# A change to a kernel

A Trainium2 kernel in raw Bass. Each change is traced through the code before it is run; then its result is given, and at the end why.

## The inputs

From the reference program:

~~~python
D_MODEL = 1024
BATCH = 1
SEQ = 512
DEPTH = 1
PLE_DIM = 256
MIX_WIDTH = D_MODEL
ATTN_WIDTH = MIX_WIDTH // 2
CONV_WIDTH = MIX_WIDTH - ATTN_WIDTH
V_DIM = 64
NOPE_DIM = 64
ROPE_DIM = 32
N_ATTN_HEADS = ATTN_WIDTH // V_DIM
Q_RANK = D_MODEL // 4
KV_RANK = D_MODEL // 4
N_CONV_GROUPS = 8
CONV_K = 3
IN_COLS = Q_RANK + KV_RANK + ROPE_DIM + 3 * CONV_WIDTH
D_FF = ((8 * D_MODEL // 3 + 255) // 256) * 256
ROPE_THETA = 10000.0
Q_BLOCK = 128
EPS = 1e-6
DEPTH_2 = 2
CHUNK = 64
N_MIXERS = 2
RET_HEADS = 4
RET_DK = D_MODEL // RET_HEADS
RET_DV = 2 * RET_DK
RET_QK = RET_HEADS * RET_DK
RET_VW = RET_HEADS * RET_DV
ROPE_BASE = 10000.0
ATT_HEADS = 16
ATT_DH = D_MODEL // ATT_HEADS
PAST_CHUNKS = 8
BAND_PAST = PAST_CHUNKS * CHUNK
BAND = (PAST_CHUNKS + 1) * CHUNK
MAX_REL = 256
REL_TABLE = MAX_REL + CHUNK
D_FF_2 = 4 * D_MODEL
_drawn_inputs = setup_inputs
def setup_inputs(seed=0):
    out = dict(first_inputs(seed))
    for name, value in second_inputs(seed + 1).items():
        if name != "x":
            out[name + "_2"] = value
    return out
def setup_inputs(seed=0):
    import zlib
    import numpy as np
    out = dict(_drawn_inputs(seed))
    spreads = {}
    factors = {'ple_norm': 3.065,
     'mix_norm_g_2': 4.024,
     'ret_gn_g_2': 8.0,
     'att_rel_bias_2': 8.0,
     'mlp_norm_g_2': 3.259}
    for name, (base, spread) in spreads.items():
        noise = np.random.default_rng([zlib.crc32(name.encode()), seed]).standard_normal(out[name].shape)
        drawn = base * np.exp(spread * noise) if base else spread * noise
        out[name] = __import__('jax').numpy.asarray(drawn.astype(out[name].dtype))
    for name, factor in factors.items():
        out[name] = (out[name] * factor).astype(out[name].dtype)
    return out
~~~

## The kernel

This version passes the check below. Parts that the changes do not touch are left out, as marked.

~~~python
from contextlib import ExitStack
import concourse.bass as bass
from concourse import mybir
F32 = mybir.dt.float32
F32R = mybir.dt.float32r
I32 = mybir.dt.int32
ALU = mybir.AluOpType
ACT = mybir.ActivationFunctionType
P = 128
S = 512
D = 1024
KD = D // P
CH = 2048
EPS = 1e-6
MASKED = -3.0e38
FMIN = -3.4028235e38
# ... lines 17 to 22 left out
ROPE = 32
CONV = 512
H1 = 8
NOPE = 64
DQ = NOPE + ROPE
# ... lines 28 to 33 left out
H2 = 16
# ... lines 35 to 49 left out
    def __init__(self, prev, groups, iters=1):
        self.chunks, self.groups, self.iters = len(groups), sum(groups), iters
        self.upto = [sum(groups[:j]) for j in range(len(groups) + 1)]
        self.pair = ((self.groups + 1) // 2, self.groups // 2)
        self.prev = prev
        if prev is None:
            self.chunk0, self.group0, self.pair0 = 0, 0, (0, 0)
        else:
            self.chunk0 = prev.chunk0 + prev.chunks * prev.iters
            self.group0 = prev.group0 + prev.groups * prev.iters
            self.pair0 = tuple(prev.pair0[p] + prev.pair[p] * prev.iters for p in (0, 1))
        assert iters == 1 or self.chunks % 2 == 0
    def chunk(self, j, i=0):
        return Chunk(self, j, i)
    def group(self, pos, i=0):
        return Group(self, pos, i)
class Chunk:
    def __init__(self, ph, j, i):
        self.slot = (ph.chunk0 + j) % 2
        self.number = ph.chunk0 + j + i * ph.chunks
        self.loads = ((ph.chunk0 + j) // 2 + 1) * 16 + i * (ph.chunks // 2 * 16)
        self.early = isinstance(self.number, int) and self.number < 2
        if j >= 2:
            self.two_before = ph.group0 + i * ph.groups + ph.upto[j - 1]
        elif j == 1 and not self.early:
            self.two_before = ph.group0 + i * ph.groups
        elif not self.early:
            p = ph.prev
            self.two_before = ph.group0 - (p.upto[-1] - p.upto[-2])
class Group:
    def __init__(self, ph, pos, i):
        self.pair = pos % 2
        self.done = ph.group0 + pos + 1 + i * ph.groups
        self.empty = (ph.pair0[self.pair] + pos // 2) * 2 + i * (2 * ph.pair[self.pair])
        self.virgin = isinstance(self.empty, int) and self.empty == 0
    def bank(self, m):
        return 2 * self.pair + m
    def freed(self, m):
        return self.empty + m + 1
MIX = Phase(None, [1] * 8)
UKV = Phase(MIX, [4])
UQ = Phase(UKV, [4])
# ... lines 92 to 95 left out
GATE = Phase(FFN_LAST, [1] * 4)
RET = Phase(GATE, [1, 1, 1, 1, 1, 1, 2, 2], RH)
# ... lines 98 to 103 stand in the diff
    def __init__(self, prev, n, split):
        self.n, self.split = n, split
        self.index = prev.index + 1 if prev else 0
        self.sq0 = prev.sq0 + prev.n if prev else 0
        self.acc0 = prev.acc0 + prev.n - 1 if prev else 0
        self.out0 = prev.out0 + prev.split if prev else 0
# ... lines 110 to 119 left out
N_MLPA = Norm(N_RET, 8, 8)
N_ATT = Norm(N_MLPA, 8, 8)
N_MLPB = Norm(N_ATT, 8, 8)
N_FINAL = Norm(N_MLPB, 8, 0)
SEMAPHORES = """x_in0 x_in1 p_in rows0_in rows_in pos_in ident_in freq_in kr_in mask_in ext_in ext_out bias_in0
# ... lines 125 to 128 left out
 conv_u conv conv_out kv_hi q_rope qr_hi qr_lo q_nope_hi q_rope_in q_rope_lo_in
 att_s att_mx att_nmx att_exp att_rs att_p att_t att_hi att_lo att_pv att_ohi att_o ext_built mask_set
# ... lines 131 to 136 stand in the diff
    with ExitStack() as ctx:
        def sb(name, shape, dt=F32):
# ... lines 139 to 141 left out
        pair_free = [s["pair_free0"], s["pair_free1"]]
        x = sb("x", [P, KD, S])
        o_at = nc.sbuf_base
        o_buf = sb("o_buf", [P, 8, S])
        probs_t = nc.alloc_sbuf_tensor_at("probs_t", (P, 8, S), F32R, offset=o_at)
        hn_hi = sb("hn_hi", [P, KD, S], F32R)
        hn_lo = sb("hn_lo", [P, KD, S], F32R)
        hid_at = nc.sbuf_base
        hid_hi = sb("hid_hi", [P, 16, S], F32R)
        hid_lo = sb("hid_lo", [P, 16, S], F32R)
# ... lines 152 to 154 left out
        w_hi = sb("w_hi", [P, 2, CH], F32R)
        w_lo = sb("w_lo", [P, 2, CH], F32R)
        scr = sb("scr", [P, 6, S])
        tab = sb("tab", [P, 2, S])
        aux = sb("aux", [P, 4, S])
# ... lines 160 to 166 stand in the diff
        rstd = sb("rstd", [P, S])
        ps = ctx.enter_context(nc.psum_tensor("ps", [P, 8, S], F32))
        ssq, sq, tmp, r_bc = scr[:, 0, :], scr[:, 1:3, :], scr[:, 3:5, :], scr[:, 5, :]
        sflat = scr[:, :, :].rearrange("p a b -> p (a b)")
        mx, nmx, sm, rs, r_col = (small[:, n, :] for n in range(5))
# ... lines 172 to 203 left out
        S_OFF = [0, 128, 384, 768]
        Q_ORDER = ((3, 1), (2, 3), (0, 3), (1, 4))
        K_ORDER = ((0, 1), (1, 3), (3, 3), (2, 4))
        Q1_HI = [hn_hi[0:DQ, h, :] for h in range(H1)]
        Q1_LO = [hn_lo[0:DQ, h, :] for h in range(H1)]
# ... lines 209 to 258 stand in the diff
        def ret_v(ap, j, d):
# ... lines 260 to 262 left out
        def _(sp):
            def load(c, src, k):
                if not c.early:
                    sp.wait_ge(s["w_lo_ready"], c.number - 1)
                cols = src.shape[-1]
                dst = raw[:, c.slot, 0:k * cols].rearrange("p (k c) -> p k c", k=k)
                sp.dma_start(dst, src).then_inc(raw_ready[c.slot], 16)
# ... lines 270 to 345 left out
            a_in = T["att_w_in_2"][0].rearrange("(k p) (t g c) -> t g p k c", p=P, t=3, c=256)
# ... lines 347 to 353 stand in the diff
                        .then_inc(s[f"bias_in{n % 4}"], 16)
            for j, (kind, g) in enumerate(ATT_ORDER):
                load(ATT.chunk(j), a_out[g] if kind == "o" else a_in["qkv".index(kind), g], 2 if kind == "o" else KD)
                if j == 1:
                    sp.wait_ge(s["ext_out"], 16)
# ... lines 359 to 368 stand in the diff
                cols = slice(half * D // 2, half * D // 2 + D // 2)
                sp.dma_start(out[0, :, cols].rearrange("(t p) c -> p t c", p=P), xt[:, :, cols])\
                    .then_inc(s["out_done"], 16)
            sp.wait_ge(s["out_done"], 32)
        @block.gpsimd
        def _(pool):
# ... lines 375 to 386 left out
            def lo(number, slot):
# ... lines 388 to 410 left out
        def _(pe):
            def chunk_ready(c):
                pe.wait_ge(s["w_lo_ready"], c.number + 1)
            def three(o, hi, lo, rhs_hi, rhs_lo, start, stop):
                pe.matmul(o, hi, rhs_hi, start=start, stop=False, skip_group_check=True)
                pe.matmul(o, hi, rhs_lo, start=False, stop=False, skip_group_check=True)
                return pe.matmul(o, lo, rhs_hi, start=False, stop=stop, skip_group_check=True)
            def group_empty(g):
                if not g.virgin:
                    pe.wait_ge(pair_free[g.pair], g.empty)
# ... lines 421 to 435 left out
            def normed(norm):
                return lambda k: pe.wait_ge(s["norm_lo"], norm.out0 + k + 1)
# ... lines 438 to 494 left out
            hi = w_hi[:, c.slot, :].rearrange("p (k t c) -> p k t c", k=2, t=2)
            lo = w_lo[:, c.slot, :].rearrange("p (k t c) -> p k t c", k=2, t=2)
            pe.wait_ge(s["norm_lo"], N_KV.out0 + 2)
            for n in range(2):
                g = UKV.group(n)
                group_empty(g)
                for m in range(2):
                    heads = slice((2 * n + m) * P, (2 * n + m) * P + P)
# ... lines 503 to 517 left out
            hi = w_hi[:, c.slot, :].rearrange("p (k c) -> p k c", k=2)
            lo = w_lo[:, c.slot, :].rearrange("p (k c) -> p k c", k=2)
            pe.wait_ge(s["norm_lo"], N_Q.out0 + 2)
            for n, tiles in enumerate(((4, 6), (5, 7), (0, 1), (2, 3))):
                g = UQ.group(n)
                group_empty(g)
                for m, tile in enumerate(tiles):
                    at = slice(tile * P, tile * P + P)
                    for k in range(2):
                        ins = three(ps[:, g.bank(m), :], hi[:, k, at], lo[:, k, at],
                                    hid_hi[:, k, :], hid_lo[:, k, :], k == 0, k == 1)
                ins.then_inc(s["group_done"], 1)
# ... lines 530 to 574 stand in the diff
                        scores(a, h + 2)
                    values(a, h)
                    if h + 1 < a.heads:
                        transposes(a, h + 1)
            for n in (2, 3):
                pe.wait_ge(pair_free[n % 2], UKV.group(n).freed(1))
# ... lines 581 to 583 left out
            for n in (2, 3):
                pe.wait_ge(pair_free[n % 2], UQ.group(n).freed(1))
# ... lines 586 to 599 left out
            pt = aux[:, 2:4, :].rearrange("p a (b c) -> p (a b) c", b=2)
# ... lines 601 to 700 left out
            def mlp(ph, norm, base):
                def body(i, first=False):
# ... lines 703 to 708 left out
                    for m in range(4):
                        chunk_ready(ph.chunk(4 + m, i))
                        product(ph.chunk(4 + m, i), ph.group(4 + m, i), 8, 256, 0, hid_hi, hid_lo,
                                (lambda k: pe.wait_ge(s["mlp_lo"], base + i * 8 + k + 1)) if m == 0 else None)
                body(0, first=True)
# ... lines 714 to 760 stand in the diff
                pe.wait_ge(s["fin_tmp"], f + 1)
# ... lines 762 to 765 left out
        def _(act):
            def split(c):
                act.wait_ge(raw_ready[c.slot], c.loads)
                if not c.early:
                    act.wait_ge(s["group_done"], c.two_before)
                act.activation(w_hi[:, c.slot, :], raw[:, c.slot, :], ACT.Copy).then_inc(s["w_hi_ready"], 1)
            def group_ready(g):
                act.wait_ge(s["group_done"], g.done)
# ... lines 774 to 889 left out
            for r in range(2):
                act.wait_ge(s["q_rope"], r + 1)
                act.activation(hid_hi[:, 2 + r, :], tmp[:, r, :], ACT.Copy).then_inc(s["qr_hi"], 1)
            for h in range(H1):
                g = UQ.group(2 + h // 4)
                group_ready(g)
                act.activation(hn_hi[0:NOPE, h, :], ps[64 * (h % 2):64 * (h % 2) + 64, g.bank(h % 4 // 2), :],
                               ACT.Copy).then_inc(s["q_nope_hi"], 1)
# ... lines 898 to 920 stand in the diff
                prob_hi(a, 0)
                for h in range(a.heads):
                    empty_out(a, h)
                    if h + 1 < a.heads:
                        prob_hi(a, h + 1)
                    if h + 2 < a.heads:
                        exps(a, h + 2)
# ... lines 928 to 930 left out
            act.wait_ge(s["att_o"], H1)
# ... lines 932 to 1040 left out
            def tokens_hi(g, slot, sem):
                group_ready(g)
                for t in range(4):
                    half = slice((t % 2) * 256, (t % 2) * 256 + 256)
                    act.activation(hid_hi[:, slot + t // 2, half], ps[:, g.bank(t // 2), half], ACT.Copy,
                                   scale=r_col[:, t:t + 1]).then_inc(sem, 1)
# ... lines 1047 to 1104 left out
            def mlp(ph, norm, base, next_norm, next_gain):
# ... lines 1106 to 1131 left out
                for m in range(4):
# ... lines 1133 to 1137 left out
                    for t in range(2):
                        act.wait_ge(pair_free[g.pair], g.freed(t))
# ... lines 1140 to 1143 left out
                        split(following)
            gained_x(N_MLPA, [RET.group(n, RH - 1) for n in range(6, 10)], "mlp_norm_g_2", 0, MLP_A.chunk(1))
# ... lines 1146 to 1158 stand in the diff
            act.wait_ge(s["col_r"], 2)
            split(ATT.chunk(2))
            take(0)
# ... lines 1162 to 1177 stand in the diff
            for f in range(KD):
                act.wait_ge(s["fin_t"], f + 1)
# ... lines 1180 to 1183 left out
        def _(dve):
            def sums(norm, t, squares=sq):
# ... lines 1186 to 1188 left out
                dve.tensor_tensor(ssq, ssq, squares[:, t % 2, :], ALU.add).then_inc(s["norm_acc"], 1)
# ... lines 1190 to 1214 left out
            def tokens_lo(g, slot, sem, before):
                for t in range(4):
                    half = slice((t % 2) * 256, (t % 2) * 256 + 256)
                    dve.wait_ge(sem, before + t // 2 * 2 + 2)
                    ins = dve.scalar_tensor_tensor(hid_lo[:, slot + t // 2, half], ps[:, g.bank(t // 2), half],
                                                   r_col[:, t:t + 1], hid_hi[:, slot + t // 2, half].bitcast(F32),
                                                   ALU.mult, ALU.subtract)
                    if t % 2:
                        ins.then_inc(pair_free[g.pair], 1)
            def scaled(g, m, dst, r=r_bc):
                dve.tensor_tensor(dst, ps[:, g.bank(m), :], r, ALU.mult).then_inc(pair_free[g.pair], 1)
            def group_ready(g):
                dve.wait_ge(s["group_done"], g.done)
# ... lines 1228 to 1359 left out
            for r in range(2):
# ... lines 1361 to 1369 left out
                dve.tensor_tensor(tmp[:, r, :], tmp[:, r, :], sq[:, r, :], ALU.add).then_inc(s["q_rope"], 1)
                dve.wait_ge(s["q_rope"], r + 1)
                dve.wait_ge(s["qr_hi"], r + 1)
                dve.tensor_tensor(hid_lo[:, 2 + r, :], tmp[:, r, :], hid_hi[:, 2 + r, :].bitcast(F32),
                                  ALU.subtract).then_inc(s["qr_lo"], 1)
            for h in range(H1):
                g = UQ.group(2 + h // 4)
                dve.wait_ge(s["q_nope_hi"], h + 1)
                ins = dve.tensor_tensor(hn_lo[0:NOPE, h, :],
                                        ps[64 * (h % 2):64 * (h % 2) + 64, g.bank(h % 4 // 2), :],
                                        hn_hi[0:NOPE, h, :].bitcast(F32), ALU.subtract)
# ... lines 1381 to 1430 stand in the diff
                        probabilities(a, h + 2)
            dve.wait_ge(s["mask_in"], 16)
            attend(ATT1)
            dve.wait_ge(s["att_pv"], H1)
# ... lines 1435 to 1459 left out
            def ffn(ph, i, g_hid, kt, next_norm=None):
                for j in range(kt // 2):
                    gate, up = ph.group(2 * j, i), ph.group(2 * j + 1, i)
                    done = g_hid + 2 * j
# ... lines 1464 to 1663 left out
            for h in range(4):
                dve.memset(aux[0:64, h, 448:512], MASKED).then_inc(s["mask_set"], 1)
            mlp(MLP_A, N_MLPA, 0, N_ATT, ("mix_norm_g_2", 8))
            dve.wait_ge(s["norm_r"], N_ATT.index + 1)
            def scale(j):
                kind, four = ATT_ORDER[j]
                if kind in "qk":
                    g = ATT.group(ATT.upto[j])
                    group_ready(g)
                    before = four * 4 + 2 * "qk".index(kind)
# ... lines 1674 to 1692 stand in the diff
                if ATT_ORDER[j][0] == "o":
                    for n in parts:
                        g = ATT.group(ATT.upto[j] + n)
                        group_ready(g)
                        for m in range(2):
                            add_to(g, m, x[:, 2 * n + m, :])
# ... lines 1699 to 1719 stand in the diff
                    for t in (2 * n - 2, 2 * n - 1):
# ... lines 1721 to 1725 left out
            dve.wait_ge(s["norm_r"], N_FINAL.index + 1)
# ... lines 1727 to 1734 left out
def constants():
    import numpy as np
    f = np.float32
    half = ROPE // 2
# ... lines 1739 to 1770 left out
~~~

## The check

Each version is built for the chip and then run in the instruction-level simulator with its race detector on. The run must end, and the outputs must be finite and agree with the reference within bounds. A version can fail by a data race, a semaphore race, a deadlock, NaN or inf, wrong values, a read of memory that it has not written, or a refusal by the build. The simulator fills memory that was never written with NaN and refuses most reads of bytes that still belong to an earlier tile. The race detector takes semaphore waits and drains, with what follows from them, as order. Queue order serves between TensorE's matmuls and transposes, except in the row-tile case below; on another engine it does not order a compute instruction's write after an earlier compute instruction's read, whatever the distance. It also counts as data races, when nothing orders them, two engines on one PSUM bank and 32-partition quadrant, reads included; two matmuls from different row tiles of one tiling mode into one bank and quadrant; and two Pool instructions in which different Q7 cores both read or both write the same 16 partitions, the cores being counted from each operand's start partition. A wait on an engine's compute instruction covers its earlier compute instructions. Most reads of SBUF or PSUM bytes last written under another tensor's name are refused, padding included.

## Change 1, to the kernel above

~~~diff
--- before.py
+++ after.py
@@ -98,6 +98,11 @@
 MLP_A = Phase(RET, [1] * 8, MLP_GROUPS)
 ATT_ORDER = [(kind, g) for kind, g in zip("qkvqkvqkvoqkvooo", (0, 0, 0, 1, 1, 1, 2, 2, 2, 0, 3, 3, 3, 1, 2, 3))]
 ATT = Phase(MLP_A, [4 if kind == "o" else 1 for kind, _ in ATT_ORDER])
+ATT_PAIRS = H2 // 2
+ATT_QUARTERS = 4 * (len(ATT_ORDER) - 2)
+ATT_FIRST, ATT_EVERY = 5, 6
+def pair_at(quarter):
+    return divmod(quarter - ATT_FIRST, ATT_EVERY) if quarter >= ATT_FIRST else (-1, -1)
 MLP_B = Phase(ATT, [1] * 8, MLP_GROUPS)
 N_CHUNKS = MLP_B.chunk0 + MLP_B.chunks * MLP_B.iters
 class Norm:
@@ -131,6 +136,7 @@
  post_x o_zero ffn_hi ffn_lo ple_x ple_xhi ple_xlo ple_n ple_e
  ret_part ret_tmp ret_qk_hi ret_qk_lo ret_v_hi ret_s ret_sd ret_s_hi ret_s_lo ret_pv ret_o ret_sum
  ret_mean ret_d ret_sq ret_acc ret_var ret_ln ret_rstd ret_ys ret_gate ret_y ret_y_hi ret_y_lo
+ two_s two_mx two_nmx two_exp two_rs two_p two_t two_hi two_lo two_pv two_shift two_o two_ohi two_olo
  mlp_sq mlp_hi mlp_lo att_in_hi att_in_lo tab_scaled ffn_silu ffn_part fin_tmp fin_t fin_copied""".split()
 def build(nc, T, out):
     ext_rows = nc.dram_tensor("ext_rows", (H2, P, EXT), F32, kind="Internal").ap()
@@ -160,7 +166,9 @@
         ident = sb("ident", [P, P])
         ones = sb("ones", [P, P])
         gains = sb("gains", [P, N_GAINS])
+        ext_at = nc.sbuf_base
         ext = sb("ext", [H2, EXT])
+        att_tmp1 = nc.alloc_sbuf_tensor_at("att_tmp1", (P, S), F32, offset=ext_at)
         freq = sb("freq", [P, 2])
         eps = sb("eps", [P, 1])
         small = sb("small", [P, 5, 8])
@@ -209,50 +217,72 @@
         K1_HI = [hid_hi[0:DQ, 4 + h, :] for h in range(H1)]
         K1_LO = [hid_lo[0:DQ, 4 + h, :] for h in range(H1)]
         class Attention:
-            def __init__(self, base, heads, group=None, narrow=False):
-                self.base, self.heads, self.group, self.narrow = base, heads, group, narrow
-                self.block2 = group is not None
-                self.slot = 8 * (group % 2) if self.block2 else 0
-            def n(self, h):
-                return self.base + h
+            def __init__(self, heads):
+                self.heads = heads
             def first(self, h):
-                return self.n(h) == 0
+                return h == 0
             def rows(self, h):
                 return slice(64 * (h % 2), 64 * (h % 2) + 64)
             def qk(self, h):
-                if self.block2:
-                    q, k = self.slot + h // 2, self.slot + 2 + h // 2
-                    r = self.rows(h)
-                    return [(hid_hi[r, q, :], hid_hi[r, k, :]), (hid_hi[r, q, :], hid_lo[r, k, :]),
-                            (hid_lo[r, q, :], hid_hi[r, k, :])]
                 return [(Q1_HI[h], K1_HI[h]), (Q1_HI[h], K1_LO[h]), (Q1_LO[h], K1_HI[h])]
             def v(self, ap, h, j):
-                if self.block2:
-                    at = (j % 2) * 256 + (h // 2) * P
-                    return ap[:, self.slot + 4 + j // 2, at:at + P]
                 return ap[:, 12 + j, (h // 2) * P:(h // 2) * P + P]
             def pt(self, lo, j):
-                ap = probs_t[:, 4 * lo + j, :] if self.block2 else (hid_hi, hid_lo)[lo][:, j, :]
-                return ap[:, 0:512 - 128 * j]
-            def out(self, ap, h):
-                return ap[self.rows(h), self.slot + 6 + h // 2, :]
+                return (hid_hi, hid_lo)[lo][:, j, 0:512 - 128 * j]
             def score_sb(self, h, t):
-                at = (0 if self.narrow else h % 2) * 1280 + S_OFF[t]
+                at = (h % 2) * 1280 + S_OFF[t]
                 return sflat[:, at:at + 128 * (t + 1)]
             def score_ps(self, t):
                 b, at = {3: (0, 0), 2: (1, 0), 0: (1, 384), 1: (2, 0)}[t]
-                return ps[:, b + 4 * self.narrow, at:at + 128 * (t + 1)]
+                return ps[:, b, at:at + 128 * (t + 1)]
             def trans_ps(self, j):
                 b, at = {0: (3, 0), 1: (4, 0), 3: (4, 384), 2: (5, 0)}[j]
-                return ps[:, b + self.narrow, at:at + 512 - 128 * j]
+                return ps[:, b, at:at + 512 - 128 * j]
             def out_bank(self, h):
-                return 7 if self.narrow else 6 + h % 2
+                return 6 + h % 2
             def out_ps(self, h):
                 return ps[self.rows(h), self.out_bank(h), :]
-        ATT1 = Attention(0, H1)
-        ATT2 = [Attention(H1 + 4 * g, 4, g, narrow=g < 3) for g in range(H2 // 4)]
-        def att2_head(n):
-            return ATT2[n // 4], n % 4
+        ATT1 = Attention(H1)
+        EARLY, LATE = (3, 2, 0), (1,)
+        MASK_AT = {(3, 0): 1, (3, 1): 2, (2, 0): 5, (2, 1): 6, (0, 0): 5, (0, 1): 6, (1, 0): 7, (1, 1): 8}
+        def token_values(group, j):
+            return (hid_hi, hid_lo)[j // 2][:, 8 * (group % 2) + 4 + j % 2, :]
+        def token_parts(group, j):
+            both = token_values(group, j).rearrange("p (h n c) -> p n h c", h=4, n=2)
+            return both[:, 0], both[:, 1]
+        class Pair:
+            def __init__(self, p):
+                self.p, self.group, self.half = p, p // 2, p % 2
+                self.slot = 8 * (self.group % 2)
+            def rows(self, b):
+                return slice(64 * b, 64 * b + 64)
+            def qk(self, b):
+                q, k, r = self.slot + self.half, self.slot + 2 + self.half, self.rows(b)
+                return [(hid_hi[r, q, :], hid_hi[r, k, :]), (hid_hi[r, q, :], hid_lo[r, k, :]),
+                        (hid_lo[r, q, :], hid_hi[r, k, :])]
+            def v_both(self, b, j):
+                at = (2 * self.half + b) * P
+                return token_values(self.group, j)[:, at:at + P]
+            def pt(self, lo, j):
+                return probs_t[:, 4 * lo + j, 0:512 - 128 * j]
+            def out(self, ap):
+                return ap[:, self.slot + 6 + self.half, :]
+            def bias(self, b, t):
+                return aux[:, 2 * self.half + b, 512 - 128 * (t + 1):]
+            def score_sb(self, b, t):
+                at = b * 1280 + S_OFF[t]
+                return sflat[:, at:at + 128 * (t + 1)]
+            def score_ps(self, b, t):
+                bank, at = {3: ((4, 7), 0), 1: ((4, 7), 0), 2: ((5, 6), 0), 0: ((5, 6), 384)}[t]
+                return ps[:, bank[b], at:at + 128 * (t + 1)]
+            def trans_ps(self, b, j):
+                bank, at = {0: ((4, 7), 0), 1: ((5, 4), 0), 3: ((5, 4), 384), 2: ((6, 6), 256 * b)}[j]
+                return ps[:, bank[b], at:at + 512 - 128 * j]
+            def out_ps(self, b):
+                return ps[:, 5 + b, :]
+        PAIRS = [Pair(p) for p in range(ATT_PAIRS)]
+        att_tmp = (rstd[:, :], att_tmp1[:, :])
+        o_sum, o_shift = tab[:, 0, :], tab[:, 1, :]
         def ret_score(j):
             b, at = {0: (4, 0), 1: (5, 0), 3: (5, 384), 2: (6, 0)}[j]
             return ps[:, b, at:at + 512 - 128 * j]
@@ -347,7 +377,7 @@
             a_out = T["att_w_out_2"][0].rearrange("(g k p) c -> g p k c", p=P, k=2)
             def load_bias(n):
                 if n >= 4:
-                    sp.wait_ge(s["att_mx"], (H1 + n - 3) * 4)
+                    sp.wait_ge(s["two_mx"], 8 * ((n - 4) // 2) + 8)
                 for q0, width in ((0, 448), (64, 512)):
                     rows = ext_rows[n].rearrange("q e -> (q e)")[0:P * (EXT - 1)].rearrange("(q e) -> q e", e=EXT - 1)
                     sp.dma_start(aux[q0:q0 + 64, n % 4, 0:width], rows[q0:q0 + 64, 127:127 + width])\
@@ -359,10 +389,10 @@
                     sp.wait_ge(s["mask_set"], 4)
                     for n in range(4):
                         load_bias(n)
-                if 6 <= j < 15:
-                    load_bias(j - 2)
-            for n in range(13, H2):
-                load_bias(n)
+                if j in (6, 8, 9, 11, 12, 14):
+                    pair = 2 + (6, 8, 9, 11, 12, 14).index(j)
+                    load_bias(2 * pair)
+                    load_bias(2 * pair + 1)
             load_mlp(MLP_B, 1)
             for half in range(2):
                 sp.wait_ge(s["fin_copied"], 4 * half + 4)
@@ -530,45 +560,35 @@
                 if n == 0:
                     stat(N_CONVG)
             def scores(a, h):
-                if a.block2 and h == 0:
-                    pe.wait_ge(s["att_in_lo"], a.group * 4 + 4)
-                if not a.block2:
-                    g = UQ.group(2 + h // 4)
-                    pe.wait_ge(pair_free[g.pair], g.freed(h % 4 // 2))
+                g = UQ.group(2 + h // 4)
+                pe.wait_ge(pair_free[g.pair], g.freed(h % 4 // 2))
                 for t, bank_read in Q_ORDER:
                     if not a.first(h):
-                        pe.wait_ge(s["att_mx"], a.n(h) * 4 - 4 + bank_read)
+                        pe.wait_ge(s["att_mx"], h * 4 - 4 + bank_read)
                     for n, (q, k) in enumerate(a.qk(h)):
                         ins = pe.matmul(a.score_ps(t), q[:, t * P:(t + 1) * P], k[:, 0:(t + 1) * P],
                                         start=(n == 0), stop=(n == 2), skip_group_check=True)
                     ins.then_inc(s["att_s"], 1)
             def transposes(a, h):
-                pe.wait_ge(s["att_p"], a.n(h) * 4 + 4)
+                pe.wait_ge(s["att_p"], h * 4 + 4)
                 for j, bank_read in K_ORDER:
                     if not a.first(h):
-                        pe.wait_ge(s["att_lo"], a.n(h) * 4 - 4 + bank_read)
+                        pe.wait_ge(s["att_lo"], h * 4 - 4 + bank_read)
                     for t in range(j, 4):
                         ins = pe.transpose(a.trans_ps(j)[:, (t - j) * P:(t - j + 1) * P],
                                            a.score_sb(h, t)[:, j * P:(j + 1) * P], ident[:, :])
                     ins.then_inc(s["att_t"], 1)
             def values(a, h):
-                if a.narrow:
-                    pe.wait_ge(s["att_o"], a.n(h))
-                elif h >= 2 or a.block2:
-                    pe.wait_ge(s["att_o"], a.n(h) - 1)
-                if a.block2 and h == 0:
-                    g = ATT.group(ATT.upto[ATT_ORDER.index(("v", a.group))])
-                    pe.wait_ge(pair_free[g.pair], g.freed(1))
+                if h >= 2:
+                    pe.wait_ge(s["att_o"], h - 1)
                 for n, (j, _) in enumerate(K_ORDER):
-                    pe.wait_ge(s["att_lo"], a.n(h) * 4 + n + 1)
+                    pe.wait_ge(s["att_lo"], h * 4 + n + 1)
                     ins = three(ps[:, a.out_bank(h), j * P:], a.v(hid_hi, h, j), a.v(hid_lo, h, j),
                                 a.pt(0, j), a.pt(1, j), n == 0, n == 3)
                 ins.then_inc(s["att_pv"], 1)
-            def attend(a, between=None):
+            def attend(a):
                 scores(a, 0)
                 scores(a, 1)
-                if between:
-                    between()
                 transposes(a, 0)
                 for h in range(a.heads):
                     if h + 2 < a.heads:
@@ -714,47 +734,91 @@
                 with pe.Fori(1, MLP_GROUPS) as i:
                     body(i)
             mlp(MLP_A, N_MLPA, 0)
-            def att_product(j, halfway=None, act_wait=None):
+            def pair_scores(p, tiles):
+                a = PAIRS[p]
+                if tiles is EARLY and a.half == 0:
+                    pe.wait_ge(s["att_in_lo"], a.group * 4 + 4)
+                for t in tiles:
+                    if tiles is LATE:
+                        pe.wait_ge(s["two_mx"], 8 * p + 2)
+                    elif p and t == 3:
+                        pe.wait_ge(s["two_lo"], 8 * p)
+                    elif p and t == 2:
+                        pe.wait_ge(s["two_o"], 2 * p)
+                    for n in range(3):
+                        for b in range(2):
+                            q, k = a.qk(b)[n]
+                            ins = pe.matmul(a.score_ps(b, t), q[:, t * P:(t + 1) * P], k[:, 0:(t + 1) * P],
+                                            start=(n == 0), stop=(n == 2), skip_group_check=True)
+                            if n == 2:
+                                ins.then_inc(s["two_s"], 1)
+            def pair_transposes(p, b):
+                a = PAIRS[p]
+                pe.wait_ge(s["two_p"], 8 * p + 4 * b + 4)
+                for j, _ in K_ORDER:
+                    if b and j == 1:
+                        pe.wait_ge(s["two_lo"], 8 * p + 1)
+                    for t in range(j, 4):
+                        ins = pe.transpose(a.trans_ps(b, j)[:, (t - j) * P:(t - j + 1) * P],
+                                           a.score_sb(b, t)[:, j * P:(j + 1) * P], ident[:, :])
+                    ins.then_inc(s["two_t"], 1)
+            def pair_values(p, b):
+                a = PAIRS[p]
+                if a.half == 0 and b == 0:
+                    g = ATT.group(ATT.upto[ATT_ORDER.index(("v", a.group))])
+                    pe.wait_ge(pair_free[g.pair], g.freed(1))
+                for n, (j, _) in enumerate(K_ORDER):
+                    pe.wait_ge(s["two_lo"], 8 * p + 4 * b + n + 1)
+                    o, v = a.out_ps(b)[:, j * P:], a.v_both(b, j)
+                    pe.matmul(o, v, a.pt(0, j), start=(n == 0), stop=False, skip_group_check=True)
+                    ins = pe.matmul(o, v, a.pt(1, j), start=False, stop=(n == 3), skip_group_check=True)
+                ins.then_inc(s["two_pv"], 1)
+            def token_quarter(c, g, t):
+                hi = w_hi[:, c.slot, :].rearrange("p (k c) -> p k c", k=KD)
+                lo = w_lo[:, c.slot, :].rearrange("p (k c) -> p k c", k=KD)
+                if t == 0:
+                    group_empty(g)
+                o = ps[:, g.bank(t // 2), (t % 2) * 256:(t % 2) * 256 + 256]
+                at = slice(t * P, t * P + P)
+                for k in range(KD):
+                    ins = three(o, hn_hi[:, k, at], hn_lo[:, k, at], hi[:, k, :], lo[:, k, :], k == 0, k == KD - 1)
+                if t == 3:
+                    ins.then_inc(s["group_done"], 1)
+            def att_quarter(j, n):
                 kind, four = ATT_ORDER[j]
                 c, g = ATT.chunk(j), ATT.group(ATT.upto[j])
-                chunk_ready(c)
+                if n == 0:
+                    chunk_ready(c)
                 if kind == "v":
-                    token_major(c, g, halfway)
+                    token_quarter(c, g, n)
                 elif kind == "o":
-                    pe.wait_ge(s["att_o"], ATT2[four].n(3) + 1)
-                    for n in range(4):
-                        if n == 2 and halfway:
-                            halfway()
-                        out = slice(ATT2[four].slot + 6, ATT2[four].slot + 8)
-                        product(c, ATT.group(ATT.upto[j] + n), 2, 1024, 2 * n, hid_hi[:, out, :], hid_lo[:, out, :])
+                    if n == 0:
+                        pe.wait_ge(s["two_olo"], 2 * four + 2)
+                    out = slice(8 * (four % 2) + 6, 8 * (four % 2) + 8)
+                    product(c, ATT.group(ATT.upto[j] + n), 2, 1024, 2 * n, hid_hi[:, out, :], hid_lo[:, out, :])
                 else:
-                    product(c, g, KD, 256, 0, hn_hi, hn_lo, act_wait or (lambda k: k == 3 and halfway and halfway()))
-            att_product(0, act_wait=normed(N_ATT))
+                    product(c, g, KD, 256, 0, hn_hi, hn_lo, None, range(2 * n, 2 * n + 2), n == 0, n == 3)
+            chunk_ready(ATT.chunk(0))
+            product(ATT.chunk(0), ATT.group(0), KD, 256, 0, hn_hi, hn_lo, normed(N_ATT))
             stat_columns(N_ATT)
             stat(N_ATT)
-            att_product(1)
-            att_product(2, lambda: scores(*att2_head(0)))
-            for n in range(12):
-                transposes(*att2_head(n))
-                def halfway():
-                    values(*att2_head(n))
-                    if n < 11:
-                        scores(*att2_head(n + 1))
-                if n < 11:
-                    att_product(3 + n, halfway)
-                else:
-                    halfway()
-            def while_scored():
-                pe.wait_ge(s["att_mx"], ATT2[3].n(1) * 4 + 4)
-                att_product(14)
-                for n in (2, 3):
-                    g = ATT.group(ATT.upto[14] + n)
-                    pe.wait_ge(pair_free[g.pair], g.freed(1))
-            for n in (2, 3):
-                g = ATT.group(ATT.upto[13] + n)
-                pe.wait_ge(pair_free[g.pair], g.freed(1))
-            attend(ATT2[3], while_scored)
-            att_product(15)
+            chunk_ready(ATT.chunk(1))
+            product(ATT.chunk(1), ATT.group(1), KD, 256, 0, hn_hi, hn_lo)
+            for quarter in range(ATT_QUARTERS):
+                p, phase = pair_at(quarter)
+                if 0 <= p < ATT_PAIRS:
+                    if phase == 0:
+                        pair_scores(p, EARLY)
+                    if phase == 1:
+                        pair_scores(p, LATE)
+                    if phase == 3:
+                        pair_transposes(p, 0)
+                    if phase == 4:
+                        pair_values(p, 0)
+                        pair_transposes(p, 1)
+                    if phase == 5:
+                        pair_values(p, 1)
+                att_quarter(2 + quarter // 4, quarter % 4)
             mlp(MLP_B, N_MLPB, MLP_GROUPS * 8)
             stat(N_FINAL)
             for f in range(KD):
@@ -898,23 +962,20 @@
             rsqrt(N_CONVG, CONV)
             split(WOUT.chunk(1))
             def exps(a, h):
-                act.wait_ge(s["att_nmx"], a.n(h) + 1)
+                act.wait_ge(s["att_nmx"], h + 1)
                 for t in range(4):
                     col = slice(4 * (h % 2) + t, 4 * (h % 2) + t + 1)
                     act.activation(a.score_sb(h, t), a.score_sb(h, t), ACT.Exp, bias=nmx[:, col],
                                    accum_out=sm[:, col]).then_inc(s["att_exp"], 1)
             def prob_hi(a, h):
                 if not a.first(h):
-                    act.wait_ge(s["att_pv"], a.n(h))
+                    act.wait_ge(s["att_pv"], h)
                 for j, done in K_ORDER:
-                    act.wait_ge(s["att_t"], a.n(h) * 4 + done)
+                    act.wait_ge(s["att_t"], h * 4 + done)
                     act.activation(a.pt(0, j), a.trans_ps(j), ACT.Copy).then_inc(s["att_hi"], 1)
             def empty_out(a, h):
-                act.wait_ge(s["att_pv"], a.n(h) + 1)
-                if a.block2:
-                    act.activation(a.out(hid_hi, h), a.out_ps(h), ACT.Copy).then_inc(s["att_ohi"], 1)
-                else:
-                    act.activation(o_buf[a.rows(h), h // 2, :], a.out_ps(h), ACT.Copy).then_inc(s["att_o"], 1)
+                act.wait_ge(s["att_pv"], h + 1)
+                act.activation(o_buf[a.rows(h), h // 2, :], a.out_ps(h), ACT.Copy).then_inc(s["att_o"], 1)
             def attend(a):
                 exps(a, 0)
                 exps(a, 1)
@@ -1146,13 +1207,17 @@
             mlp(MLP_A, N_MLPA, 0, N_ATT, ("mix_norm_g_2", 8))
             def take(j):
                 kind, four = ATT_ORDER[j]
-                g, slot = ATT.group(ATT.upto[j]), ATT2[four].slot
+                g, slot = ATT.group(ATT.upto[j]), 8 * (four % 2)
                 if kind == "v":
-                    tokens_hi(g, slot + 4, s["att_in_hi"])
+                    group_ready(g)
+                    for t in range(4):
+                        at = slice((t % 2) * 256, (t % 2) * 256 + 256)
+                        act.activation(token_parts(four, t)[0], ps[:, g.bank(t // 2), at].rearrange("p (h c) -> p h c", h=4),
+                                       ACT.Copy, scale=r_col[:, t:t + 1]).then_inc(s["att_in_hi"], 1)
                 elif kind != "o":
                     for m in range(2):
                         act.wait_ge(pair_free[g.pair], g.freed(m))
-                        act.activation(hid_hi[:, slot + 2 * "qk".index(kind) + m, :], tmp[:, m, :], ACT.Copy)\
+                        act.activation(hid_hi[:, slot + 2 * "qk".index(kind) + m, :], att_tmp[m], ACT.Copy)\
                             .then_inc(s["att_in_hi"], 1)
             rsqrt_columns(1, D)
             rsqrt(N_ATT, D)
@@ -1162,16 +1227,54 @@
             group_ready(ATT.group(1))
             split(ATT.chunk(3))
             take(1)
-            exps(*att2_head(0))
-            for n in range(12):
-                take(2 + n)
-                prob_hi(*att2_head(n))
-                split(ATT.chunk(4 + n))
-                empty_out(*att2_head(n))
-                if n < 11:
-                    exps(*att2_head(n + 1))
-            attend(ATT2[3])
-            split(MLP_B.chunk(0))
+            def pair_exps(p, b):
+                a = PAIRS[p]
+                act.wait_ge(s["two_nmx"], 2 * p + b + 1)
+                for t in range(4):
+                    col = slice(4 * b + t, 4 * b + t + 1)
+                    act.activation(a.score_sb(b, t), a.score_sb(b, t), ACT.Exp, bias=nmx[:, col],
+                                   accum_out=sm[:, col]).then_inc(s["two_exp"], 1)
+            def pair_prob_hi(p, b):
+                if p or b:
+                    act.wait_ge(s["two_pv"], 2 * p + b)
+                for j, done in K_ORDER:
+                    act.wait_ge(s["two_t"], 8 * p + 4 * b + done)
+                    act.activation(PAIRS[p].pt(0, j), PAIRS[p].trans_ps(b, j), ACT.Copy).then_inc(s["two_hi"], 1)
+            def pair_shift(p, b):
+                act.wait_ge(s["two_pv"], 2 * p + b + 1)
+                if p or b:
+                    act.wait_ge(s["two_o"], 2 * p + b)
+                here, there = PAIRS[p].rows(b), PAIRS[p].rows(1 - b)
+                act.activation(o_shift[here, :], PAIRS[p].out_ps(b)[there, :], ACT.Copy).then_inc(s["two_shift"], 1)
+            def pair_out_hi(p):
+                a = PAIRS[p]
+                if a.group >= 2:
+                    act.wait_ge(s["group_done"], ATT.group(ATT.upto[ATT_ORDER.index(("o", a.group - 2))] + 3).done)
+                act.wait_ge(s["two_o"], 2 * p + 2)
+                act.activation(a.out(hid_hi), o_sum, ACT.Copy).then_inc(s["two_ohi"], 1)
+            for quarter in range(ATT_QUARTERS + 1):
+                p, phase = pair_at(quarter)
+                j = 1 + quarter // 4
+                if quarter % 4 == 0 and 1 < j < 15:
+                    group_ready(ATT.group(ATT.upto[j + 1] - 1))
+                    split(ATT.chunk(j + 2) if j < 14 else MLP_B.chunk(0))
+                if phase == 1 and p:
+                    pair_out_hi(p - 1)
+                if 0 <= p < ATT_PAIRS:
+                    if phase == 1:
+                        pair_exps(p, 0)
+                        pair_exps(p, 1)
+                    if phase == 3:
+                        pair_prob_hi(p, 0)
+                    if phase == 4:
+                        pair_prob_hi(p, 1)
+                    if phase == 5:
+                        pair_shift(p, 0)
+                        pair_shift(p, 1)
+                        if p == ATT_PAIRS - 1:
+                            pair_out_hi(p)
+                if quarter % 4 == 0 and 1 < j < 15:
+                    take(j)
             gained_x(N_MLPB, [ATT.group(ATT.groups - n) for n in (4, 3, 2, 1)], "mlp_norm_g_2", 8, MLP_B.chunk(1))
             mlp(MLP_B, N_MLPB, MLP_GROUPS * 8, N_FINAL, None)
             rsqrt(N_FINAL, D)
@@ -1381,50 +1484,38 @@
                 if h % 2:
                     ins.then_inc(pair_free[g.pair], 1)
             def masked_scores(a, h):
-                if a.block2:
-                    dve.wait_ge(s["mask_set"], 4)
-                    dve.wait_ge(s[f"bias_in{h}"], a.group * 32 + 32)
                 for t, done in Q_ORDER:
-                    dve.wait_ge(s["att_s"], a.n(h) * 4 + done)
+                    dve.wait_ge(s["att_s"], h * 4 + done)
                     col = 4 * (h % 2) + t
-                    dve.tensor_tensor_reduce(a.score_sb(h, t), a.score_ps(t),
-                                             aux[:, h if a.block2 else 1, 512 - 128 * (t + 1):],
-                                             1.0 if a.block2 else DQ ** -0.5, FMIN, ALU.add, ALU.max,
+                    dve.tensor_tensor_reduce(a.score_sb(h, t), a.score_ps(t), aux[:, 1, 512 - 128 * (t + 1):],
+                                             DQ ** -0.5, FMIN, ALU.add, ALU.max,
                                              mx[:, col:col + 1]).then_inc(s["att_mx"], 1)
-                dve.wait_ge(s["att_mx"], a.n(h) * 4 + 4)
+                dve.wait_ge(s["att_mx"], h * 4 + 4)
                 four = slice(4 * (h % 2), 4 * (h % 2) + 4)
                 dve.tensor_scalar(nmx[:, four], mx[:, four], -1.0, None, ALU.mult).then_inc(s["att_nmx"], 1)
             def probabilities(a, h):
                 four = slice(4 * (h % 2), 4 * (h % 2) + 4)
-                dve.wait_ge(s["att_exp"], a.n(h) * 4 + 4)
+                dve.wait_ge(s["att_exp"], h * 4 + 4)
                 dve.reciprocal(rs[:, four], sm[:, four]).then_inc(s["att_rs"], 1)
-                dve.wait_ge(s["att_rs"], a.n(h) + 1)
+                dve.wait_ge(s["att_rs"], h + 1)
                 for t in range(4):
                     col = 4 * (h % 2) + t
                     dve.tensor_scalar(a.score_sb(h, t), a.score_sb(h, t), rs[:, col:col + 1], None, ALU.mult)\
                         .then_inc(s["att_p"], 1)
             def prob_lo(a, h):
                 for j, done in K_ORDER:
-                    dve.wait_ge(s["att_hi"], a.n(h) * 4 + done)
+                    dve.wait_ge(s["att_hi"], h * 4 + done)
                     dve.tensor_tensor(a.pt(1, j), a.trans_ps(j), a.pt(0, j).bitcast(F32), ALU.subtract)\
                         .then_inc(s["att_lo"], 1)
-            def out_lo(a, h):
-                dve.wait_ge(s["att_ohi"], a.n(h) - H1 + 1)
-                dve.tensor_tensor(a.out(hid_lo, h), a.out_ps(h), a.out(hid_hi, h).bitcast(F32), ALU.subtract)\
-                    .then_inc(s["att_o"], 1)
-            def attend(a, between=None):
+            def attend(a):
                 masked_scores(a, 0)
                 masked_scores(a, 1)
                 probabilities(a, 0)
                 probabilities(a, 1)
-                if between:
-                    between()
                 prob_lo(a, 0)
                 for h in range(a.heads):
                     if h + 2 < a.heads:
                         masked_scores(a, h + 2)
-                    if a.block2:
-                        out_lo(a, h)
                     if h + 1 < a.heads:
                         prob_lo(a, h + 1)
                     if h + 2 < a.heads:
@@ -1674,19 +1765,27 @@
                     if before:
                         dve.wait_ge(s["att_in_lo"], before)
                     for m in range(2):
-                        dve.scalar_tensor_tensor(tmp[:, m, :], ps[:, g.bank(m), :],
+                        dve.scalar_tensor_tensor(att_tmp[m], ps[:, g.bank(m), :],
                                                  DH ** -0.5 if kind == "q" else 1.0, r_bc, ALU.mult, ALU.mult)\
                             .then_inc(pair_free[g.pair], 1)
             def take(j):
                 kind, four = ATT_ORDER[j]
-                slot = ATT2[four].slot
+                slot = 8 * (four % 2)
                 if kind == "v":
-                    tokens_lo(ATT.group(ATT.upto[j]), slot + 4, s["att_in_hi"], four * 8 + 4)
+                    g = ATT.group(ATT.upto[j])
+                    for t in range(4):
+                        at = slice((t % 2) * 256, (t % 2) * 256 + 256)
+                        hi_part, lo_part = token_parts(four, t)
+                        dve.wait_ge(s["att_in_hi"], four * 8 + 4 + t // 2 * 2 + 2)
+                        ins = dve.scalar_tensor_tensor(lo_part, ps[:, g.bank(t // 2), at].rearrange("p (h c) -> p h c", h=4),
+                                                       r_col[:, t:t + 1], hi_part.bitcast(F32), ALU.mult, ALU.subtract)
+                        if t % 2:
+                            ins.then_inc(pair_free[g.pair], 1)
                 elif kind != "o":
                     at = 2 * "qk".index(kind)
                     for m in range(2):
                         dve.wait_ge(s["att_in_hi"], four * 8 + at + m + 1)
-                        dve.tensor_tensor(hid_lo[:, slot + at + m, :], tmp[:, m, :],
+                        dve.tensor_tensor(hid_lo[:, slot + at + m, :], att_tmp[m],
                                           hid_hi[:, slot + at + m, :].bitcast(F32), ALU.subtract)\
                             .then_inc(s["att_in_lo"], 1)
             def add_out(j, parts):
@@ -1699,21 +1798,80 @@
             for j in range(2):
                 scale(j)
                 take(j)
-            masked_scores(*att2_head(0))
-            probabilities(*att2_head(0))
-            for n in range(12):
-                scale(2 + n)
-                take(2 + n)
-                prob_lo(*att2_head(n))
-                if n < 11:
-                    add_out(3 + n, (0, 1))
-                out_lo(*att2_head(n))
-                if n < 11:
-                    masked_scores(*att2_head(n + 1))
-                    add_out(3 + n, (2,))
-                    probabilities(*att2_head(n + 1))
-                    add_out(3 + n, (3,))
-            attend(ATT2[3], lambda: add_out(14, range(4)))
+            def pair_masked(p, tiles):
+                a = PAIRS[p]
+                if tiles is EARLY:
+                    for b in range(2):
+                        dve.wait_ge(s[f"bias_in{2 * a.half + b}"], a.group * 32 + 32)
+                for t in tiles:
+                    for b in range(2):
+                        dve.wait_ge(s["two_s"], 8 * p + MASK_AT[t, b])
+                        col = 4 * b + t
+                        dve.tensor_tensor_reduce(a.score_sb(b, t), a.score_ps(b, t), a.bias(b, t), 1.0, FMIN, ALU.add,
+                                                 ALU.max, mx[:, col:col + 1]).then_inc(s["two_mx"], 1)
+            def pair_negated(p, b):
+                dve.wait_ge(s["two_mx"], 8 * p + MASK_AT[1, b])
+                four = slice(4 * b, 4 * b + 4)
+                dve.tensor_scalar(nmx[:, four], mx[:, four], -1.0, None, ALU.mult).then_inc(s["two_nmx"], 1)
+            def pair_probabilities(p, b):
+                four = slice(4 * b, 4 * b + 4)
+                dve.wait_ge(s["two_exp"], 8 * p + 4 * b + 4)
+                dve.reciprocal(rs[:, four], sm[:, four]).then_inc(s["two_rs"], 1)
+                dve.wait_ge(s["two_rs"], 2 * p + b + 1)
+                for t in range(4):
+                    col = 4 * b + t
+                    score = PAIRS[p].score_sb(b, t)
+                    dve.tensor_scalar(score, score, rs[:, col:col + 1], None, ALU.mult).then_inc(s["two_p"], 1)
+            def pair_prob_lo(p, b):
+                a = PAIRS[p]
+                for j, done in K_ORDER:
+                    dve.wait_ge(s["two_hi"], 8 * p + 4 * b + done)
+                    dve.tensor_tensor(a.pt(1, j), a.trans_ps(b, j), a.pt(0, j).bitcast(F32), ALU.subtract)\
+                        .then_inc(s["two_lo"], 1)
+            def pair_sum(p, b):
+                here = PAIRS[p].rows(b)
+                dve.wait_ge(s["two_shift"], 2 * p + b + 1)
+                if b == 0 and p:
+                    dve.wait_ge(s["two_ohi"], p)
+                dve.tensor_tensor(o_sum[here, :], PAIRS[p].out_ps(b)[here, :], o_shift[here, :], ALU.add)\
+                    .then_inc(s["two_o"], 1)
+            def pair_out_lo(p):
+                a = PAIRS[p]
+                dve.wait_ge(s["two_ohi"], p + 1)
+                dve.tensor_tensor(a.out(hid_lo), o_sum, a.out(hid_hi).bitcast(F32), ALU.subtract)\
+                    .then_inc(s["two_olo"], 1)
+            dve.wait_ge(s["mask_set"], 4)
+            for quarter in range(ATT_QUARTERS):
+                p, phase = pair_at(quarter)
+                j = 1 + quarter // 4
+                if quarter % 4 == 0 and j > 1:
+                    scale(j)
+                if 0 <= p < ATT_PAIRS:
+                    if phase == 0:
+                        pair_masked(p, EARLY)
+                    if phase == 1:
+                        pair_masked(p, LATE)
+                        pair_negated(p, 0)
+                        pair_negated(p, 1)
+                        if p:
+                            pair_out_lo(p - 1)
+                    if phase == 2:
+                        pair_probabilities(p, 0)
+                        pair_probabilities(p, 1)
+                    if phase == 3:
+                        pair_prob_lo(p, 0)
+                    if phase == 4:
+                        pair_prob_lo(p, 1)
+                    if phase == 5:
+                        pair_sum(p, 0)
+                        pair_sum(p, 1)
+                        if p == ATT_PAIRS - 1:
+                            pair_out_lo(p)
+                if quarter % 4 == 0 and j > 1:
+                    take(j)
+                if quarter and j + (quarter % 4 != 0) < 15:
+                    add_out(1 + (quarter + 3) // 4, ((quarter - 1) % 4,))
+            add_out(14, (3,))
             for n in range(4):
                 add_out(15, (n,))
                 if n:
~~~

### Trace

1. Hunks in order.
- Constants: `ATT_QUARTERS`, `ATT_FIRST, ATT_EVERY = 5, 6`, `pair_at`.
- Semaphores: fourteen `two_*`.
- SBUF: `att_tmp1` [128, 512] fp32 at the address of `ext`.
- `Attention` keeps block 1 only. `Pair` covers two heads in PSUM banks 4 to 7, with scores in `sflat`. `att_tmp` is `rstd` plus `att_tmp1`; `o_sum` and `o_shift` lie in `tab`.
- SP: bias loads wait on `two_mx`, two per pair.
- PE: block 1 loses the block 2 branches. Block 2 becomes a loop of quarter chunks with phases.
- ACT: `take`, `pair_exps`, `pair_prob_hi`, `pair_shift`, `pair_out_hi`.
- DVE: `masked_scores` and the rest simplified; `scale` and `take` via `att_tmp`; the pair functions; the quarter loop with `add_out`.

2. Sizes. `ATT_ORDER` has 16 entries, so `ATT_QUARTERS = 4 * 14 = 56`. PE quarter q runs chunk 2 + q // 4, part q % 4. Pair p starts at quarter 5 + 6p: pair 0 at 5, pair 3 at 23, pair 7 at 47, whose phase 5 is quarter 52.

3. Do early scores collide in a bank? `two_s` counts (3,0)=1, (3,1)=2, (2,0)=3, (2,1)=4, (0,0)=5, (0,1)=6. Tiles 2 and 0 share bank 5 for b = 0, and DVE waits for 5 before reading either. Tile 1 re-enters banks 4 and 7 after `pe.wait_ge(s["two_mx"], 8 * p + 2)`, both tile 3 reads. `MASK_AT` matches the increments.

4. Transposes and values. For b = 0 the transposes use bank 4 (j=0), 5 (j=1, 3), 6 (j=2). `pair_values(p, 0)` goes to bank 5 only after `two_lo` reaches 8p + 4, the last read of those transposes. The b = 1 transposes go to 7, 4 and 6 after that. `pair_values(p, 1)` goes to bank 6 after 8p + 8. The next pair's tile 3 waits `two_lo` 8p and its tile 2 waits `two_o` 2p. Nothing overlaps here.

5. Score SBUF: b = 1 ends at 1280 + 1280 = 2560 columns, the end of scr row 4. `r_bc` is row 5, so it survives. `tmp` would be overwritten, which is why `att_tmp` exists.

6. Bias reuse: head 4 waits `two_mx` 8, all of pair 0; head 15 waits 8 * 5 + 8 = 48, all of pair 5. `bias_in` receives 32 per head, matching `a.group * 32 + 32`. Pair 7's bias follows chunk 14's load and needs pair 5, finished at quarter 36, before quarter 47. No cycle.

7. Output order. Chunk 15 begins at PE quarter 52 and waits `two_olo` 8; DVE's `pair_out_lo(7)` is in its own quarter 52, after `pair_values(7, 1)`, which precedes the chunk on PE. `pair_out_hi(6)` on ACT at quarter 48 waits chunk 13's last group, PE quarter 47. Both advance.

8. `att_tmp1` over `ext`. What orders the `ext_out` DMA's read of `ext` before DVE's write in `scale(0)`? The visible wait, `sp.wait_ge(s["ext_out"], 16)`, stands after chunk 1's load, so groups 0 and 1 do not depend on it, and DVE's wait for `mask_set` comes later and concerns DVE itself. The lines that issue that DMA and possible other waits are left out, so this stays an open suspicion.

9. DVE `add_out`, by hand. The call is `add_out(1 + (quarter + 3) // 4, ((quarter - 1) % 4,))` under `j + (quarter % 4 != 0) < 15`, with j = 1 + quarter // 4.
- Quarter 29: j = 8, test 9; chunk 9, part 0.
- Quarter 32: j = 9; chunk 9, part 3.
- Quarter 48: j = 13; chunk 13, part 3.
- Quarters 49, 50, 51: j = 13, test 14; chunk 14, parts 0, 1, 2.
- Quarter 52: j = 14, remainder 0, test 14 < 15 true; 1 + 55 // 4 = 14 and 51 % 4 = 3: chunk 14, part 3.
- Quarters 53 to 55: test 15, skipped.
After the loop stands `add_out(14, (3,))`. Is it a repeat? Yes: chunk 14 is kind `o`, so part 3 is added twice into x tiles 6 and 7.

10. Consequence in PSUM. ATT's chunk 14 part 3 is group `upto[14] + 3`; chunk 15 part 1 is two groups later, so `pos % 2` gives the same pair and the same two banks. PE's part 1 product runs after `group_empty`, a count of `pair_free` that the first addition completes. The first is needed because `g.empty` counts two frees per earlier group of the pair.
DVE's second addition waits only `group_ready` of the chunk 14 group, long met. PE does not wait for that second read before writing part 1, and DVE does not wait for part 1 before reading. The Trainium skill's PSUM page says a TensorE write and a VectorE read of one bank and quadrant need a semaphore between them.

11. Could another wait close it? PE at quarter 53 emits no pair work, as `pair_at(53)` is (8, 0), past the last pair. `two_olo` is met in DVE quarter 52, before the duplicate. DVE quarters 53 to 55 issue nothing that waits on PE. The increment inside `add_to` is left out, but the passing accounting of two frees per group requires it. With it, the duplicate also advances `pair_free` by two, so part 3 of chunk 15 can enter its banks before part 1's addition reads them. If it has none, the accesses of step 10 are still unordered.

12. Deadlock? Extra frees only release waits earlier. The increments come from one DVE queue, so no rival incrementer appears.

13. Ranking. The repeated addition would give wrong values in x tiles 6 and 7 on any schedule, but the race detector should report the unordered PE write and DVE read of the same bank during the run, before values are compared. The `ext` alias, if unguarded, is a data race as well and earlier. The forecast is a data race.

Verdict before the run: it fails with a data race (chance of passing: 6 in 100).

### Result

The version failed with a data race.

~~~text
PsumBankConflict: PSUM bank conflict (core 0): PE WRITE(ps) and the earlier Activation READ(ps) both use PSUM bank 5, partitions 0-31, and nothing orders them: the earlier instruction is Activation instruction #699 and engine PE is only synchronized with Activation instructions through #697.
Prior Instruction I-9873 : ACT Activation wait:S[two_t]>=3 out=[dt.float32r@probs_t_49_set+1536:[[4096, 128], [1, 128]]] in=[dt.float32@ps_set+2944:[[4096, 128], [1, 128]], 0, 1, 0] func=ActivationFunctionType.Copy  update:S[two_hi]++1
Current Instruction I-6243 :  PE Matmult wait:S[two_lo]>=1 out=[dt.float32@ps_set+2560:[[4096, 128], [1, 512]]] in=[dt.float32r@probs_t_49_set:[[4096, 128], [1, 512]], dt.float32r@hid_hi_set+2048:[[8192, 128], [1, 128]]] start_tensor_calc=True stop_tensor_calc=False tile_size=(128, 128) tile_position=(0, 0) 
~~~

## Trying a fix

Pair 0, b = 0. PE's write at ps+2560, waiting `two_lo`>=1, is the first matmul of `pair_values(0, 0)`: j = 0, all 512 columns of bank 5. Activation #699 reads ps+2944, column 384 of that bank: `trans_ps(0, 3)`. `two_lo` 1 covers the j = 0 copy, #697, but not j = 1 and 3, both in bank 5. The change's wait `8 * p + 4 * b + n + 1` therefore comes too early; step 4's claim of 8p + 4 is false for the first matmul. For b = 1, output bank 6 holds transpose 2, read last. A repair must await every transpose read; raising that wait's constant to 4 serves both heads and keeps the bank layout. Separately, `add_out(14, (3,))` repeats quarter 52's addition, as step 9 counted, and is removed too.

~~~diff
--- before.py
+++ after.py
@@ -769,5 +769,5 @@
                     pe.wait_ge(pair_free[g.pair], g.freed(1))
                 for n, (j, _) in enumerate(K_ORDER):
-                    pe.wait_ge(s["two_lo"], 8 * p + 4 * b + n + 1)
+                    pe.wait_ge(s["two_lo"], 8 * p + 4 * b + 4)
                     o, v = a.out_ps(b)[:, j * P:], a.v_both(b, j)
                     pe.matmul(o, v, a.pt(0, j), start=(n == 0), stop=False, skip_group_check=True)
@@ -1872,5 +1872,4 @@
                 if quarter and j + (quarter % 4 != 0) < 15:
                     add_out(1 + (quarter + 3) // 4, ((quarter - 1) % 4,))
-            add_out(14, (3,))
             for n in range(4):
                 add_out(15, (n,))
~~~

`two_lo` reaches 8p + 4b + 4 only after DVE has read all four transposes, each behind its ACT copy, so banks 5 and 6 are free when the values begin. The last matmuls already needed that count, so no new cycle arises. Removing the repeat leaves one addition per part and two frees per group. The remaining risk lies in the left-out `product` and `add_to`, and in later phases that the first run never reached. Chance of passing: 83 in 100.

The patched version failed with a data race.

~~~text
RaceCondition: Single-core race (core 0)
WRITE(hid_hi) without proper synchronization with prior op WRITE(hid_hi) which is Activation instruction #875, but this WRITE is only synchronized with Activation instructions through #874.
Prior Instruction I-10230 : ACT Activation wait:S[two_o]>=16 out=[dt.float32r@hid_hi_set+7680:[[8192, 128], [1, 512]]] in=[dt.float32@tab_set:[[1024, 128], [1, 512]], 0, 1, 0] func=ActivationFunctionType.Copy  update:S[two_ohi]++1
Current Instruction I-10233 : ACT Activation wait:S[two_o]>=16 out=[dt.float32r@hid_hi_set+7680:[[8192, 128], [1, 512]]] in=[dt.float32@tab_set:[[1024, 128], [1, 512]], 0, 1, 0] func=ActivationFunctionType.Copy  update:S[two_ohi]++1
~~~

### A second try, on top of the first

The bank 5 conflict is gone; a second fault that it hid now shows. Both instructions are the same Activation copy: `tab` to hid_hi column 7680, slot 15, waiting `two_o`>=16 and raising `two_ohi`. That is `pair_out_hi(7)`: slot 8 + 6 + 1. ACT issues it at quarter 52, phase 5, under `p == ATT_PAIRS - 1`. Its loop runs to quarter 56, and `pair_at(54)` is (8, 1), so the change's `if phase == 1 and p:`, which stands outside the `0 <= p < ATT_PAIRS` guard, issues `pair_out_hi(7)` again as #876. Nothing orders it after #875. A repair must issue pair 7 once. Bounding the phase 1 call matches DVE, whose `pair_out_lo(p - 1)` stands inside the guard, and keeps the copy in quarter 52; the PE and DVE pair calls are all guarded.

~~~diff
--- before.py
+++ after.py
@@ -1259,5 +1259,5 @@
                     group_ready(ATT.group(ATT.upto[j + 1] - 1))
                     split(ATT.chunk(j + 2) if j < 14 else MLP_B.chunk(0))
-                if phase == 1 and p:
+                if phase == 1 and 0 < p < ATT_PAIRS:
                     pair_out_hi(p - 1)
                 if 0 <= p < ATT_PAIRS:
~~~

Phase 1 now issues the output copies of pairs 0 to 6, at p = 1 to 7, and quarter 52 issues pair 7, so `two_ohi` ends at 8. DVE's largest wait on it is `two_ohi` 8, so no waiter loses an increment. The removed copy was the only call past the last pair. What remains is the tail: chunk 15, the final additions and MLP_B, whose left-out lines may hold another fault, though the change touches little there. Chance of passing: 86 in 100.

The patched version passed the check.

The run confirms the patched version in the simulator; it was not run on a chip. The fault is cured with slightly more order than needed: for b = 0 the matmuls for j = 0, 1 and 3 also await transpose 2 in bank 6, where 8p + 3, the last read in bank 5, would do. The first try's "A repair must await every transpose read" therefore asks too much for b = 0. Removing `add_out(14, (3,))` was not tested alone. "as #876" is an inference: the message prints no number for the second copy.

## Why change 1 failed

Two engines on one PSUM bank and quadrant must be ordered, by the check and by the Trainium skill's PSUM page. The old `n + 1` wait was safe because output banks 6 and 7, or 7 when narrow, held no transposes. The second fault falls under the race detector's rule that queue order alone does not order two ACT writes. The first is real on a chip: the matmul can overwrite unread transposes, and a collision raises an error.

The trace in hindsight. The right outcome was reached by a wrong cause.

Step 4 decided it and is false: "goes to bank 5 only after `two_lo` reaches 8p + 4" should be 8p + 1. The b = 1 half, "after 8p + 8", should be 8p + 5. "Nothing overlaps here" fails for banks 5 and 6.

Step 13 expected the repeated addition to be reported; the run stopped in pair 0, long before it.

Steps 9 and 10 rightly found the repeated `add_out(14, (3,))`; its effect was never run, since the first patch removed it together with the early wait. Step 11's account of `add_to` rests on left-out lines.

Step 7 names `pair_out_hi(6)` at quarter 48 but does not follow ACT's loop to quarter 54, where the second fault lay.

Step 8's doubt is answered by the pass: the patched version leaves `att_tmp1` over `ext` as it was.

To carry over. When matmul outputs are moved into a PSUM bank and quadrant that another engine still accesses, check that the first output write is ordered after the last of those accesses, substituting n = 0 into the wait rather than taking its final value. When a loop runs past its last item, check each call outside the range guard.
